# A change to a kernel

A Trainium2 kernel in Tile. Each change is traced through the code before it is run; then its result is given, and at the end why.

## The inputs

From the reference program:

~~~python
D_MODEL = 1024
BATCH = 1
SEQ = 1024
DEPTH = 2
CTX_LEN = 256
GRID_W = 64
Q_BLOCK = 128
ROPE_THETA = 10000.0
NORM_EPS = 1e-6
N_MIXERS = 2
GQA_HEADS = 16
GQA_KV_HEADS = 4
GQA_GROUP = GQA_HEADS // GQA_KV_HEADS
GQA_HEAD_DIM = 64
GQA_WIDTH = GQA_HEADS * GQA_HEAD_DIM
GQA_KV_WIDTH = GQA_KV_HEADS * GQA_HEAD_DIM
GQA_IN_COLS = 2 * GQA_KV_WIDTH + 2 * GQA_WIDTH
GQA_CTX_COLS = 2 * GQA_KV_WIDTH
MLA_HEADS = 16
MLA_NOPE = 64
MLA_ROPE = 32
MLA_V = 64
MLA_Q_LORA = 384
MLA_KV_LORA = 256
MLA_WIDTH = MLA_HEADS * MLA_V
MLA_CTX_COLS = MLA_KV_LORA + MLA_ROPE
MLA_IN_COLS = MLA_CTX_COLS + MLA_Q_LORA + MLA_WIDTH
kernel_name = "hybrid_gqa_mla_diffusion_block"
_drawn_inputs = setup_inputs
def setup_inputs(seed: int = 0) -> dict:
    key = jax.random.key(seed)
    ks = jax.random.split(key, 24)
    D = D_MODEL
    return {
        "x": _normal(ks[0], (BATCH, SEQ, D), 1.0),
        "c": _normal(ks[1], (BATCH, D), 1.0),
        "ctx": _normal(ks[2], (BATCH, CTX_LEN, D), 1.0),
        "c_ctx": _normal(ks[3], (D,), 1.0),
        "l0_w_mod": _normal(ks[4], (D, 3 * D), 0.5 * D ** -0.5),
        "l0_b_mod": _normal(ks[5], (3 * D,), 0.01),
        "l0_norm": _gain(ks[6], D),
        "l0_w_in": _normal(ks[7], (D, GQA_IN_COLS), D ** -0.5),
        "l0_q_norm": _gain(ks[8], GQA_HEAD_DIM),
        "l0_k_norm": _gain(ks[9], GQA_HEAD_DIM),
        "l0_w_out": _normal(ks[10], (GQA_WIDTH, D), GQA_WIDTH ** -0.5),
        "l1_w_mod": _normal(ks[11], (D, 3 * D), 0.5 * D ** -0.5),
        "l1_b_mod": _normal(ks[12], (3 * D,), 0.01),
        "l1_norm": _gain(ks[13], D),
        "l1_w_in": _normal(ks[14], (D, MLA_IN_COLS), D ** -0.5),
        "l1_kv_a_norm": _gain(ks[15], MLA_KV_LORA),
        "l1_w_kv_b": _normal(ks[16], (MLA_KV_LORA, MLA_HEADS * (MLA_NOPE + MLA_V)), MLA_KV_LORA ** -0.5),
        "l1_q_a_norm": _gain(ks[17], MLA_Q_LORA),
        "l1_w_q_b": _normal(ks[18], (MLA_Q_LORA, MLA_HEADS * (MLA_NOPE + MLA_ROPE)), MLA_Q_LORA ** -0.5),
        "l1_q_norm": _gain(ks[19], MLA_NOPE + MLA_ROPE),
        "l1_k_nope_norm": _gain(ks[20], MLA_NOPE),
        "l1_k_rope_norm": _gain(ks[21], MLA_ROPE),
        "l1_w_out": _normal(ks[22], (MLA_WIDTH, D), MLA_WIDTH ** -0.5),
    }
def setup_inputs(seed=0):
    import zlib
    import numpy as np
    out = dict(_drawn_inputs(seed))
    spreads = {}
    factors = {'ctx': 8.0,
     'c_ctx': 3.369,
     'l0_b_mod': 8.0,
     'l0_norm': 8.0,
     'l0_q_norm': 8.0,
     'l0_k_norm': 8.0,
     'l1_b_mod': 8.0,
     'l1_norm': 8.0,
     'l1_kv_a_norm': 8.0,
     'l1_q_a_norm': 8.0,
     'l1_w_q_b': 4.025,
     'l1_q_norm': 8.0,
     'l1_k_nope_norm': 8.0,
     'l1_k_rope_norm': 21.726}
    for name, (base, spread) in spreads.items():
        noise = np.random.default_rng([zlib.crc32(name.encode()), seed]).standard_normal(out[name].shape)
        drawn = base * np.exp(spread * noise) if base else spread * noise
        out[name] = __import__('jax').numpy.asarray(drawn.astype(out[name].dtype))
    for name, factor in factors.items():
        out[name] = (out[name] * factor).astype(out[name].dtype)
    return out
~~~

## The kernel

This version passes the check below. Parts that the changes do not touch are left out, as marked.

~~~python
from contextlib import ExitStack
import numpy as np
import concourse.bass as bass
import concourse.tile as tile
from concourse import mybir
from concourse.masks import make_identity
from concourse._compat import with_exitstack
F32 = mybir.dt.float32
F32R = mybir.dt.float32r
BF16 = mybir.dt.bfloat16
AF = mybir.ActivationFunctionType
ALU = mybir.AluOpType
AX = mybir.AxisListType
PSUM = bass.MemoryType.PSUM
DRAM = bass.MemoryType.DRAM
P = 128
D = 1024
KT = D // P
NL = 1024
NC = 256
NT = NL + NC
TL = NL // P
# ... lines 23 to 27 left out
def hybrid_kernel(ctx: ExitStack, tc: tile.TileContext, ins: dict, out: bass.AP):
    nc = tc.nc
    pe, act, dve, pool, sp = nc.tensor, nc.scalar, nc.vector, nc.gpsimd, nc.sync
    x_in = ins["x"][0]
    ctx_in = ins["ctx"][0]
    const = ctx.enter_context(tc.tile_pool(name="const", bufs=1))
# ... lines 34 to 67 left out
    def mm3(ps, lh, ll, rh, rl, ks, first=True, last=True, between=None):
        ks = list(ks)
# ... lines 70 to 75 left out
    def staged(items, *stages):
        items = list(items)
        held = {}
        for t in range(len(items) + len(stages) - 1):
            for j, stage in enumerate(stages):
                i = t - j
                if 0 <= i < len(items):
                    held[i] = stage(items[i], held.get(i))
    def later(item, held):
        return held
    def rstd_of(small, ss, n, tag):
        w = ss.shape[-1]
        ms = small.tile([P, w], F32, name=tag + "_ms", tag=tag + "_ms")
        dve.tensor_scalar(ms, ss, 1.0 / n, EPS, op0=ALU.mult, op1=ALU.add)
# ... lines 90 to 97 left out
    def sub_any(lo, a, b, share):
        lo_turn[0] += 1
        eng = dve if share and lo_turn[0] % share == 0 else pool
        eng.tensor_sub(lo, a, b)
    def load_weight(w, kt, c0, cols, share=2, slot=None, todo=None):
        a, b = slot or ring_pair()
        pitch = -(-cols // 64) * 64
        wh, wl = (t[:, : kt * pitch].rearrange("p (k n) -> p k n", n=pitch)[:, :, :cols] for t in (a, b))
        src = w[:, c0:c0 + cols].rearrange("(k p) n -> p k n", p=P)
        wid = min(cols, 1024)
        step = max(1, 1024 // cols)
        for k in range(0, kt, step):
            for c in range(0, cols, wid):
                n = min(step, kt - k)
                def piece(k=k, n=n, c=c):
                    r = rawp.tile([P, 1024], F32, name="wraw", tag="wraw")
                    rv = r[:, : n * wid].rearrange("p (k n) -> p k n", n=wid)
                    ks, cs = slice(k, k + n), slice(c, c + wid)
                    sp.dma_start(rv, src[:, ks, cs])
                    def parts():
                        for j in range(n):
                            act.copy(wh[:, k + j, cs], rv[:, j, :])
                            sub_any(wl[:, k + j, cs], rv[:, j, :], raw(wh[:, k + j, cs]), share)
                    return parts
                if todo is None:
                    piece()()
                else:
                    todo.append(piece)
        return wh, wl
    fold = const.tile([P, 2], F32, name="fold")
# ... lines 128 to 177 stand in the diff
        def __init__(self):
            self.todo = []
        def at(self, t, fn, *args):
            self.todo.append((t, len(self.todo), fn, args))
        def run(self):
            engines = mybir.EngineType
            with tc.manual_schedule(engines={engines.PE, engines.Activation, engines.DVE, engines.Pool, engines.SP}):
                for _, _, fn, args in sorted(self.todo, key=lambda e: e[:2]):
                    fn(*args)
    def norm_rows(xt, small):
        junk = small.tile([P, D], BF16, name="junk", tag="junk", bufs=1)
        ss = small.tile([P, 1], F32, name="xss", tag="xss")
        act.activation(junk, xt, AF.Square, accum_out=ss)
        rs = rstd_of(small, ss, D, "x")
        dve.tensor_scalar(xt, xt, rs, None, op0=ALU.mult)
    def modulate(l, pair, xs, hT, ps_tp, tmpp, share=2, k2s=range(KT // 2)):
        cond = 1 if pair == 4 else 0
        hh, hl = hT[cond]
        cs = slice(0, 256) if cond else slice(pair * 256, pair * 256 + 256)
        for k2 in k2s:
            t = ps_tp.tile([P, 512], F32, name="tp", tag="tp")
            for kk in range(2):
                for j in range(2):
                    k = 2 * k2 + kk
                    pe.transpose(t[:, kk * 256 + j * P: kk * 256 + (j + 1) * P], xs[j][:, k * P:(k + 1) * P], ident)
            h = tmpp.tile([P, 512], F32, name="hmod", tag="w512")
            for kk in range(2):
                k = 2 * k2 + kk
                dve.tensor_scalar(h[:, kk * 256:(kk + 1) * 256], t[:, kk * 256:(kk + 1) * 256],
                                  A[l][:, k, cond:cond + 1], Bv[l][:, k, cond:cond + 1], op0=ALU.mult, op1=ALU.add)
# ... lines 208 to 211 left out
    def h_cols(hT, tt):
        hh, hl = hT[0 if tt < TL else 1]
        cs = slice((tt % TL) * P, (tt % TL + 1) * P)
# ... lines 215 to 231 left out
    class Attention:
        def __init__(self, l, units, ops):
            self.l, self.units, self.ops = l, units, ops
            self.state = {}
            self.vcache = {}
            self.kcache = {}
            self.sm = sm_pool
            self.step = 0
            self.deferred = []
            self.totals = []
            self.turns = []
            self.started = 0
            self.done = 0
            self.todo = []
            self.last_lat = [u for u in units if u["kind"] == "lat"][-1]
# ... lines 247 to 263 left out
        def load_v(self, u):
            key, w = u["vg"], self.ops["vw"]
            if key not in self.vcache:
                v = self.vp.tile([P, TT, w], F32, name="v", tag="v")
                c0 = key[1]
# ... lines 269 to 321 left out
            ps = self.ps_s.tile([P, 1024], F32, name="st", tag="st")
# ... lines 323 to 336 left out
        def add_up(self, u, parts, last):
            s = self.state[id(u)]
            held = s.setdefault("parts", [])
# ... lines 340 to 369 left out
        def finish(self, u):
# ... lines 371 to 375 left out
            def parts(dst):
                if lat:
                    r = slice(64 * u["par"], 64 * u["par"] + 64)
                    return [(slice(64 * n, 64 * n + 64), dst[u["pair"], r, 512 * n:512 * n + 512], lambda t: t)
                            for n in range(2)]
                g = u["g"]
                return [(slice(0, P), dst[2 * g:2 * g + 2, :, NL:].rearrange("a p n -> p a n"),
                         lambda t: t.rearrange("p (a n) -> p a n", a=2))]
# ... lines 384 to 415 left out
        def run(self, lead, ahead, extra, tail):
            count = lead
            parts = None
            with tc.manual_schedule(engines={mybir.EngineType.PE, mybir.EngineType.DVE, mybir.EngineType.Activation}):
                for t, u in enumerate(self.units):
# ... lines 421 to 431 left out
                    for group in (kts[:cut], kts[cut:]):
                        if not group:
                            continue
                        end = group[-1] == kts[-1]
# ... lines 436 to 458 left out
                        if t % 2 and end:
                            if parts:
                                parts()
                            parts = extra.pop(0)() if extra else None
# ... lines 463 to 469 left out
    def fetch_o(l, tt, r, ks):
        cs = slice(tt * P, (tt + 1) * P)
# ... lines 472 to 474 left out
        for tt, r in enumerate(rs):
            fetch_o(l, tt, r, slice(0, KT - 1))
        return rs
    def out_proj(l, ws, resid, sink, nt, op, xp, gp, ps_y, first, started, by_half):
        gb = {}
        together = len(first)
        def load(tt):
            oh = op.tile([P, KT, P], F32R, name="oh", tag="oh")
            ol = op.tile([P, KT, P], F32R, name="ol", tag="ol")
            xt = xp.tile([P, D], F32, name="xt", tag="xt")
            ys = [ps_y.tile([P, 512], F32, name="y", tag="mm") for _ in range(2)]
            return oh, ol, xt, ys
        def load_x(tt, t):
            cond = 0 if tt < TL else 1
            if cond not in gb:
                gb[cond] = gp.tile([P, D], F32, name="gb", tag="gb")
# ... lines 491 to 497 left out
        def mult(t, ks, first, last):
            oh, ol, xt, ys = t
            for n in range(2):
                wh, wl = ws[n]
                mm3(ys[n], lambda k: oh[:, k, :], lambda k: ol[:, k, :],
                    lambda k: wh[:, k, :], lambda k: wl[:, k, :], ks, first, last)
        def add(tt, t):
            oh, ol, xt, ys = t
            cond = 0 if tt < TL else 1
# ... lines 507 to 516 left out
        for tt, t in enumerate(ready):
            split_o(t, first[tt], slice(0, KT - 1))
        started()
        for tt, t in enumerate(ready):
            fetch_o(l, tt, first[tt], slice(KT - 1, KT))
            split_o(t, first[tt], slice(KT - 1, KT))
        for tt, t in enumerate(ready):
# ... lines 524 to 526 left out
        for tt in range(together):
            mult(ready[tt], range(KT - 1, KT), False, True)
            add(tt, ready[tt])
        for tt in range(together, nt):
# ... lines 531 to 540 left out
    ps_mm = stP.enter_context(tc.tile_pool(name="psmm0", bufs=4, space=PSUM, reuse_waits="tile"))
    stT = ExitStack()
    ps_tp = stT.enter_context(tc.tile_pool(name="pstp0", bufs=3, space=PSUM, reuse_waits="tile"))
    ps_mod = stT.enter_context(tc.tile_pool(name="psmod0", bufs=1, space=PSUM, reuse_waits="tile"))
# ... lines 545 to 552 left out
    wk = stR.enter_context(tc.tile_pool(name="wk0", bufs=6, **right))
    tab = stR.enter_context(tc.tile_pool(name="tab0", bufs=1, **right))
    sg2 = []
    xp = stX.enter_context(tc.tile_pool(name="xp0", bufs=4, **right))
    mp = [stM.enter_context(tc.tile_pool(name="modw", bufs=1, reuse_waits="tile"))]
    plan = Plan()
    def cond_load():
        rows = wk.tile([P, 512], F32, name="condrows", tag="w512")[:16, :P]
        act.dma_start(rows[0:8, :], ins["c"][0].rearrange("(a p) -> a p", p=P))
        act.dma_start(rows[8:16, :], ins["c_ctx"].rearrange("(a p) -> a p", p=P))
        return rows
    def cols_load():
        rows = wk.tile([P, 512], F32, name="colrows", tag="w512")[:64, :P]
        for l in range(2):
            act.dma_start(rows[32 * l:32 * l + 24, :], ins[f"l{l}_b_mod"].rearrange("(a p) -> a p", p=P))
            act.dma_start(rows[32 * l + 24:32 * l + 32, :], ins[f"l{l}_norm"].rearrange("(a p) -> a p", p=P))
        return rows
    def cond_setup(rows):
        dve.reduce_sum(fold, ident.rearrange("p (j i) -> p i j", j=4)[:, 0:2, :], axis=AX.X)
        t = ps_tp.tile([P, 512], F32, name="tp", tag="tp")[:, :16]
        pe.transpose(t, rows, ident[:16, :16])
        th = const.tile([P, 16], F32, name="condth")
        act.activation(th, t, AF.Tanh, scale=0.5)
        u = const.tile([P, 16], F32, name="condu")
        dve.scalar_tensor_tensor(u, th, 1.0, t, op0=ALU.add, op1=ALU.mult)
        dve.tensor_scalar(s32[:, :, 0:2], u.rearrange("p (j k) -> p k j", k=KT), 0.5, None, op0=ALU.mult)
    def cols_setup(rows):
        t = ps_tp.tile([P, 512], F32, name="tp", tag="tp")[:, :64]
        pe.transpose(t, rows, ident[:64, :64])
# ... lines 582 to 588 stand in the diff
        def squares():
            junk = small.tile([P, D], BF16, name="junk", tag="junk", bufs=1)
            st["ss"] = small.tile([P, 1], F32, name="xss", tag="xss")
            act.activation(junk, xs[tt], AF.Square, accum_out=st["ss"])
        def root():
            st["rs"] = rstd_of(small, st["ss"], D, "x")
        def scale():
            dve.tensor_scalar(xs[tt], xs[tt], st["rs"], None, op0=ALU.mult)
        for d, fn in zip(steps, (squares, root, scale)):
            plan.at(t + d, fn)
    def mod_group(pair, g, t, ts, on_act, low, d=0.45):
        cond = 1 if pair == 4 else 0
        cs = slice(0, 256) if cond else slice(pair * 256, pair * 256 + 256)
        st = {}
        def turn():
            st["t"] = ps_tp.tile([P, 512], F32, name="tp", tag="tp")
            for kk in range(2):
                for j in range(2):
                    k = 2 * g + kk
                    pe.transpose(st["t"][:, kk * 256 + j * P: kk * 256 + (j + 1) * P],
                                 xs[2 * pair + j][:, k * P:(k + 1) * P], ident)
        def scale():
            st["h"] = wk.tile([P, 512], F32, name="hmod", tag="w512")
            for kk in range(2):
                k = 2 * g + kk
                dst, src = (v[:, kk * 256:(kk + 1) * 256] for v in (st["h"], st["t"]))
                a, b = A[0][:, k, cond:cond + 1], Bv[0][:, k, cond:cond + 1]
                if kk < on_act:
                    act.activation(dst, src, AF.Identity, scale=a, bias=b)
                else:
                    dve.tensor_scalar(dst, src, a, b, op0=ALU.mult, op1=ALU.add)
        def cast():
            st["hv"] = st["h"].rearrange("p (k n) -> p k n", k=2)
            st["hi"] = hT[cond][0][:, 2 * g:2 * g + 2, cs]
            act.copy(st["hi"], st["hv"])
        def rest():
            low.tensor_sub(hT[cond][1][:, 2 * g:2 * g + 2, cs], st["hv"], raw(st["hi"]))
        plan.at(t, turn)
        plan.at(ts, scale)
# ... lines 628 to 651 stand in the diff
        pieces, held = [], []
        def alloc():
            ws[nm] = load_weight(w_in0, KT, c0, 512, 2, todo=pieces)
        plan.at(begin, alloc)
        for i in range(4):
            plan.at(loads[i], lambda: held.append(pieces.pop(0)()))
            plan.at(splits[i], lambda i=i: held[i]())
    acc = {}
    def products(nm, tt, i):
        if i == 0:
            acc[nm, tt] = ps_mm.tile([P, 512], F32, name="mm", tag="mm")
        lh, ll = h_cols(hT, tt)
        w = ws[nm]
        mm3(acc[nm, tt], lh, ll, lambda k: w[0][:, k, :], lambda k: w[1][:, k, :], range(2 * i, 2 * i + 2), i == 0, i == 3)
    def finish_tile(nm, tt, e, nh, tabset, dst_h, dst_l, pair0, late=0):
        st = {}
        n = nh * 64
        def squares():
            st["ps"] = ps = acc.pop((nm, tt))[:, :]
            st["sq"] = wk.tile([P, 512], F32, name="sq", tag="w512")
            act.activation(st["sq"][:, :n], ps[:, :n], AF.Square)
            if nm == "kv":
                st["v"] = wk.tile([P, 512], F32, name="v0", tag="w512")
                act.copy(st["v"][:, :256], ps[:, 256:512])
# ... lines 676 to 682 stand in the diff
            st["rs"] = rstd_of(small, ss[:, :nh], 64, f"h{nh}")
            pv = ps.rearrange("p (h d) -> p h d", d=64)
            st["t1"] = t1 = wk.tile([P, 512], F32, name="t1", tag="w512")
            st["t1v"] = t1v = t1[:, :n].rearrange("p (h d) -> p h d", d=64)
            if tt < TL:
                dve.tensor_tensor(t1v, pv, cw[:, tt, :].unsqueeze(1).broadcast_to([P, nh, 64]), op=ALU.mult)
                t2 = wk.tile([P, 512], F32, name="t2", tag="w512")
                p5 = ps.rearrange("p (h a s d) -> p h a s d", a=2, s=2, d=16)
                o5 = t2[:, :n].rearrange("p (h a s d) -> p h a s d", a=2, s=2, d=16)
                sv = sw[:, tt, :].rearrange("p (a s d) -> p a s d", a=2, s=2)
                for s_ in range(2):
                    dve.tensor_tensor(o5[:, :, :, s_, :], p5[:, :, :, 1 - s_, :],
                                      sv[:, :, s_, :].unsqueeze(1).broadcast_to([P, nh, 2, 16]), op=ALU.mult)
                pool.tensor_add(t1[:, :n], t1[:, :n], t2[:, :n])
            else:
                dve.tensor_tensor(t1v, pv, w.unsqueeze(1).broadcast_to([P, nh, 64]), op=ALU.mult)
        def scale():
            dve.tensor_tensor(st["t1v"], st["t1v"], st["rs"].unsqueeze(2).broadcast_to([P, nh, 64]), op=ALU.mult)
        npair = nh // 2
        cs = slice(tt * P, (tt + 1) * P)
        def turn():
            st["tp"] = ps_tp.tile([P, 512], F32, name="tp", tag="tp")
            for j in range(npair):
                pe.transpose(st["tp"][:, j * P:(j + 1) * P], st["t1"][:, j * P:(j + 1) * P], ident)
        def parts():
            st["th"] = sg2[0].tile([P, 4, P], F32R, name="th", tag="th")
            st["tl"] = sg2[0].tile([P, 4, P], F32R, name="tl", tag="tl")
            split(st["th"][:, :npair, :], st["tl"][:, :npair, :], st["tp"][:, :npair * P].rearrange("p (a n) -> p a n", n=P))
        def store():
            for dst, src in ((dst_h, st["th"]), (dst_l, st["tl"])):
                sp.dma_start(dst[pair0:pair0 + npair, :, cs].rearrange("a p n -> p a n"), raw(src[:, :npair, :]))
# ... lines 714 to 722 left out
    def kv_tile(tt, e):
        finish_tile("kv", tt, e, 4, "k", k0h, k0l, 0)
    def q_tile(c, tt, slot):
        for i in range(4):
            plan.at(slot + i, products, f"q{c}", tt, i)
        finish_tile(f"q{c}", tt, slot + 4, 8, "q", q0h, q0l, 4 * c)
    def gate_tile(c, m, s0, slot):
        n = min(512, NT - s0)
        hs = slice(s0 % NL, s0 % NL + n)
        ms = slice(m * P, (m + 1) * P)
        step = 2 * 512 // n
        st = {}
        def part(k0):
            if k0 == 0:
# ... lines 737 to 739 left out
            mm3(st["ps"][:, :n], lambda k: w[0][:, k, ms], lambda k: w[1][:, k, ms],
                lambda k: hh[:, k, hs], lambda k: hl[:, k, hs], range(k0, k0 + step), k0 == 0, k0 + step == KT)
        def tanh():
            st["th"] = wk.tile([P, 512], F32, name="gth", tag="w512")
            act.activation(st["th"][:, :n], st["ps"][:, :n], AF.Tanh, scale=0.5)
        def times():
            th = st["th"]
            dve.scalar_tensor_tensor(th[:, :n], th[:, :n], 1.0, st["ps"][:, :n], op0=ALU.add, op1=ALU.mult)
        def store():
            sp.dma_start(sgd[0][4 * c + m, :, s0:s0 + n], st["th"][:, :n])
        for i in range(KT // step):
            plan.at(slot + i, part, i * step)
        e = slot + KT // step
        plan.at(e + 0.05, tanh)
        plan.at(e + 0.6, times)
# ... lines 755 to 827 stand in the diff
        mod_group(3, g, 25.5 + 3 * g, 26.2 + 3 * g, 2, pool)
        mod_group(4, g, 38.5 + 2 * g, 39.2 + 2 * g, 2, pool)
    for tt in (8, 9):
# ... lines 831 to 837 stand in the diff
            if tt >= 4:
                for i in range(4):
                    plan.at(slot + i, products, "kv", tt, i)
                slot += 4
                kv_tile(tt, slot)
        for tt in tts:
            q_tile(0, tt, slot)
            slot += 4
    weight("q1", 1024, 64, (64.2, 67.2, 70.2, 73.2), (69.7, 72.7, 75.7, 78.7))
    for tt in range(TT):
        q_tile(1, tt, slot)
        slot += 4
    weight("g0", 1536, 80, (84.2, 88.2, 92.2, 96.2), (90.2, 94.2, 98.2, 102.2))
    def more_room():
        stX.close()
        mp[0] = stR.enter_context(tc.tile_pool(name="modw2", bufs=1, **right))
    plan.at(46, more_room)
# ... lines 855 to 866 stand in the diff
    for m in range(2):
        for s0 in range(0, NT, 512):
            slot = gate_tile(0, m, s0, slot)
    plan.run()
    stR.close()
    stT.close()
    def l0_load(u, at):
        kp = at.kp
        g = u["g"]
        r = slice(64 * (g % 2), 64 * (g % 2) + 64)
# ... lines 877 to 889 left out
        if lat:
            h = u["h"]
            r = slice(64 * (h % 2), 64 * (h % 2) + 64)
# ... lines 893 to 895 left out
        else:
            for par in range(2):
                r = slice(64 * par, 64 * par + 64)
                cs = slice(512 * par, 512 * par + 512)
# ... lines 900 to 905 left out
    def l0_scores(s, kt):
        ks = slice(kt * P, (kt + 1) * P)
# ... lines 908 to 920 left out
    at = Attention(0, units, dict(scale=0.125, load=l0_load, scores=l0_scores, kbufs=2, qbufs=3, vw=256))
    stE = ExitStack()
    with tc.tile_pool(name="wkg0a", bufs=4, **right) as wkg:
# ... lines 924 to 930 left out
    with tc.tile_pool(name="wkg0b", bufs=2, **right) as wkg:
# ... lines 932 to 953 left out
    ps_mm = stP.enter_context(tc.tile_pool(name="psmm1", bufs=4, **rpsum))
    ps_tp = stT.enter_context(tc.tile_pool(name="pstp1", bufs=4, **rpsum))
    with ExitStack() as st:
        xp = st.enter_context(tc.tile_pool(name="xpp0", bufs=4, **right))
        gp = st.enter_context(tc.tile_pool(name="gp0", bufs=1, **right))
        wk = st.enter_context(tc.tile_pool(name="wk1a", bufs=3, **right))
# ... lines 960 to 965 left out
        def flush(upto):
            while len(hold) >= upto and hold:
                pair, xs = hold.pop(0)
                modulate(1, pair, xs, hT1, ps_tp, wk)
        xs_of = {}
        def sink0(tt, xt):
            if tt < TL:
                sp.dma_start(x1d[tt * P:(tt + 1) * P, :], xt)
            norm_rows(xt, small)
            xs_of.setdefault(tt // 2, []).append(xt)
# ... lines 976 to 983 left out
        def resid0(tt):
            return x_in[tt * P:(tt + 1) * P, :] if tt < TL else ctx_in[(tt - TL) * P:(tt - TL + 1) * P, :]
        out_proj(0, wo, resid0, sink0, TT, op, xp, gp, ps_mm, first, started0, False)
# ... lines 987 to 989 left out
    hT = hT1
    def proj1(tt, w, cols):
        ps = ps_mm.tile([P, 512], F32, name="mm", tag="mm")
        lh, ll = h_cols(hT, tt)
        mm3(ps[:, :cols], lh, ll, lambda k: w[0][:, k, :], lambda k: w[1][:, k, :], range(KT))
        return ps
    def bcast(tab, name, n):
        t = tab.tile([P, n], F32, name="bc_" + name)
# ... lines 998 to 1008 stand in the diff
    w_q = bcast(qtab, "l1_q_norm", 96)
    cosB, sinB = rope_tables(qtab)
    pad(qtab, 128)
    with ExitStack() as st:
        tab = st.enter_context(tc.tile_pool(name="tab1a", bufs=1, **right))
        pad(tab, 96)
        wk = st.enter_context(tc.tile_pool(name="wk1b", bufs=6, **right))
        sg2 = st.enter_context(tc.tile_pool(name="stg1a", bufs=2, **right))
        latp = st.enter_context(tc.tile_pool(name="latp1a", bufs=4, **right))
        small = st.enter_context(tc.tile_pool(name="sml1b", bufs=3, **right))
        w_kva = bcast(tab, "l1_kv_a_norm", 256)
        w_kr = bcast(tab, "l1_k_rope_norm", 32)
        w_kn = tab.tile([P, 1], F32, name="w_kn")
        for j in range(2):
            sp.dma_start(w_kn[64 * j:64 * j + 64, :], ins["l1_k_nope_norm"].rearrange("(d o) -> d o", o=1))
        wkvr = load_weight(w_in1, KT, 0, 288)
        wkvb = load_weight(ins["l1_w_kv_b"], 2, 0, 2048, 1)
        wkv_v = [w.rearrange("p k (h c d) -> p k h c d", c=2, d=64) for w in wkvb]
        def kv_compress(tt, _):
            ps = proj1(tt, wkvr, 288)
            ss = small.tile([P, 2], F32, name="kvss", tag="kvss")
            sq = wk.tile([P, 512], F32, name="sq", tag="w512")
# ... lines 1031 to 1033 left out
            dve.tensor_scalar(ms[:, 0:1], ss[:, 0:1], 1.0 / 256, EPS, op0=ALU.mult, op1=ALU.add)
            dve.tensor_scalar(ms[:, 1:2], ss[:, 1:2], 1.0 / 32, EPS, op0=ALU.mult, op1=ALU.add)
            rs = small.tile([P, 2], F32, name="kvrs", tag="kvrs")
            pool.tensor_tensor(rs, ms, mhalf[:, :2], op=ALU.pow)
            kn = wk.tile([P, 512], F32, name="kvn", tag="w512")
            dve.scalar_tensor_tensor(kn[:, :256], ps[:, :256], rs[:, 0:1], w_kva, op0=ALU.mult, op1=ALU.mult)
# ... lines 1040 to 1051 left out
        def kv_latent(tt, kn):
            cs = slice(tt * P, (tt + 1) * P)
            tp = ps_tp.tile([P, 512], F32, name="tp", tag="tp")
# ... lines 1055 to 1069 left out
        def kv_expand(tt, kv):
            kvh, kvl = kv
            held, todo = [], []
# ... lines 1073 to 1095 left out
        def kv_store(tt, held):
            cs = slice(tt * P, (tt + 1) * P)
            for g2 in range(2):
                kn = held[g2]
                tp = ps_tp.tile([P, 512], F32, name="tp", tag="tp")
# ... lines 1101 to 1104 left out
                tv = tp.rearrange("p (a n) -> p a n", n=P)
# ... lines 1106 to 1128 left out
    def l1_scores(s, kt):
        ks = slice(kt * P, (kt + 1) * P)
# ... lines 1131 to 1139 left out
    at = Attention(1, units, dict(scale=float(96 ** -0.5), load=l1_load, scores=l1_scores,
                                  kbufs=3, qbufs=3, vw=128))
    stE = ExitStack()
    with ExitStack() as st:
        wk = st.enter_context(tc.tile_pool(name="wk1c", bufs=8, **right))
        sg2 = st.enter_context(tc.tile_pool(name="stg1b", bufs=2, **right))
        latp = st.enter_context(tc.tile_pool(name="latp1b", bufs=3, **right))
        wqp = st.enter_context(tc.tile_pool(name="wqp", bufs=1, **right))
        small = st.enter_context(tc.tile_pool(name="sml1c", bufs=3, **right))
        tab = st.enter_context(tc.tile_pool(name="tab1c", bufs=1, **right))
# ... lines 1150 to 1153 left out
        for h in range(2):
            for s_ in range(2):
                o_ = h * 16 + s_ * 8
# ... lines 1157 to 1169 left out
        def q_latent(tt, qn):
            cs = slice(tt * P, (tt + 1) * P)
            tp = ps_tp.tile([P, 512], F32, name="tp", tag="tp")
# ... lines 1173 to 1180 left out
        def q_fetch(tt, _):
            cs = slice(tt * P, (tt + 1) * P)
# ... lines 1183 to 1187 left out
        def q_expand(tt, c, w, lat):
            qah, qal = lat
            held = []
# ... lines 1191 to 1214 left out
        def q_store(tt, c, held):
            cs = slice(tt * P, (tt + 1) * P)
            for q4 in range(2):
                h0 = 8 * c + 4 * q4
                tp = ps_tp.tile([P, 512], F32, name="tp", tag="tp")
# ... lines 1220 to 1226 left out
        wqb = [load_weight(ins["l1_w_q_b"], 3, 0, 768,
                           slot=[wqp.tile([P, 2304], F32R, name=n) for n in ("wqa1", "wqb1")])]
# ... lines 1229 to 1250 left out
    with tc.tile_pool(name="wkg1", bufs=4, **right) as wkg:
# ... lines 1252 to 1262 left out
    wo.append(load_weight(ins["l1_w_out"], KT, 512, 512, 0, todo=pieces))
# ... lines 1264 to 1269 left out
    with ExitStack() as st:
        op = st.enter_context(tc.tile_pool(name="opp1", bufs=4, **right))
        xp = st.enter_context(tc.tile_pool(name="xpp1", bufs=3, **right))
        gp = st.enter_context(tc.tile_pool(name="gp1", bufs=1, **right))
        ps_y = st.enter_context(tc.tile_pool(name="psy1", bufs=6, **rpsum))
        def sink1(tt, xt, ns=slice(0, D)):
            sp.dma_start(out[0, tt * P:(tt + 1) * P, ns], xt[:, ns])
# ... lines 1277 to 1279 left out
        out_proj(1, wo, lambda tt: x1d[tt * P:(tt + 1) * P, :], sink1, TL, op, xp, gp, ps_y, first, started1, True)
_INS = ["x", "c", "ctx", "c_ctx", "l0_w_mod", "l0_b_mod", "l0_norm", "l0_w_in", "l0_q_norm", "l0_k_norm", "l0_w_out",
        "l1_w_mod", "l1_b_mod", "l1_norm", "l1_w_in", "l1_kv_a_norm", "l1_w_kv_b", "l1_q_a_norm", "l1_w_q_b",
        "l1_q_norm", "l1_k_nope_norm", "l1_k_rope_norm", "l1_w_out"]
def _rope(rot_dim):
    f = np.float32
    row = np.repeat(np.arange(NL // 64, dtype=f), 64)
    col = np.tile(np.arange(64, dtype=f), NL // 64)
    axis = rot_dim // 2
    inv = np.power(f(10000.0), -np.arange(0, axis, 2, dtype=f) / f(axis)).astype(f)
# ... lines 1290 to 1296 stand in the diff
    nc = _bacc.Bacc("TRN2", target_bir_lowering=False, num_devices=1)
# ... lines 1298 to 1304 stand in the diff
    out = nc.dram_tensor("out_0", (1, NL, D), F32, kind="ExternalOutput").ap()
    with tile.TileContext(nc) as tc:
        hybrid_kernel(tc, aps, out)
    r = _run(nc, [arrays], core_ids=[0])
    return r.results[0]["out_0"]
~~~

## The check

Each version is built for the chip and then run in the instruction-level simulator with its race detector on. The run must end, and the outputs must be finite and agree with the reference within bounds. A version can fail by a data race, a semaphore race, a deadlock, NaN or inf, wrong values, a read of memory that it has not written, or a refusal by the build. The simulator fills memory that was never written with NaN and refuses most reads of bytes that still belong to an earlier tile. Tile gives a tile its slot at its first write; tiles of one tag take their slots in the order in which the code first writes them, while other ready work may be reordered; a deadlock over slots is found when the kernel is built.

## Change 1, to the kernel above

~~~diff
--- before.py
+++ after.py
@@ -128,50 +128,52 @@
     colsT = const.tile([P, 2, 32], F32, name="colsT")
     A = [const.tile([P, KT, 2], F32, name=f"A{i}") for i in range(2)]
     Bv = [const.tile([P, KT, 2], F32, name=f"B{i}") for i in range(2)]
-    class ModHalf:
-        def __init__(self, l, sec, half, pool_of, bufs, rowp, ps_mod, ps_tp):
-            self.l, self.sec, self.half = l, sec, half
+    class ModPart:
+        def __init__(self, l, sec, part, n, pool_of, bufs, rowp, ps_mod, ps_tp):
+            self.l, self.sec, self.part, self.n = l, sec, part, n
             self.pool_of, self.bufs, self.rowp, self.ps_mod, self.ps_tp = pool_of, bufs, rowp, ps_mod, ps_tp
             self.st = {}
-        def load(self, k):
-            c0 = self.sec * D + self.half * 512
-            self.st[k] = self.pool_of().tile([P, 512], F32, name="mraw", tag="mraw", bufs=self.bufs)
-            sp.dma_start(self.st[k], ins[f"l{self.l}_w_mod"][k * P:(k + 1) * P, c0:c0 + 512])
+        def load(self, k, m=1):
+            c0 = self.sec * D + self.part * self.n
+            t = self.pool_of().tile([P, m, self.n], F32, name="mraw", tag="mraw", bufs=self.bufs)
+            sp.dma_start(t, ins[f"l{self.l}_w_mod"][k * P:(k + m) * P, c0:c0 + self.n].rearrange("(m p) n -> p m n", p=P))
+            self.st.update({k + j: t[:, j, :] for j in range(m)})
         def mult(self, i):
             st = self.st
             if i == 0:
-                st["pm"] = self.ps_mod.tile([P, 512], F32, name="pm", tag="pm")
+                st["pm"] = self.ps_mod.tile([P, 512], F32, name="pm", tag="pm")[:, :self.n]
             for q in range(4 * i, 4 * i + 4):
                 c = 32 * (q % 4)
                 pe.matmul(st["pm"][c:c + 32, :], lhsT=s32[:, q, :], rhs=st.pop(q), start=q < 4, stop=q >= 4)
-        def rows(self):
-            self.st["row"] = self.rowp.tile([P, 512], F32, name="modrow", tag="w512")
-            (act.copy if self.half else dve.tensor_copy)(self.st["row"], self.st["pm"])
+        def rows(self, copy):
+            self.st["row"] = self.rowp.tile([P, 512], F32, name="modrow", tag="w512")[:, :self.n]
+            copy(self.st["row"], self.st["pm"])
         def end(self):
-            l, sec, half, st = self.l, self.sec, self.half, self.st
-            cs = slice(half * 512, half * 512 + 512)
+            l, sec, st, n = self.l, self.sec, self.st, self.n
+            cs = slice(self.part * n, self.part * n + n)
             if sec == 2:
-                brow = self.rowp.tile([P, 512], F32, name="modbrow", tag="w512")[:2, :]
+                brow = self.rowp.tile([P, 512], F32, name="modbrow", tag="w512")[:2, :n]
                 for r in range(2):
                     sp.dma_start(brow[r:r + 1, :],
                                  ins[f"l{l}_b_mod"][2 * D + cs.start:2 * D + cs.stop].rearrange("(o n) -> o n", o=1))
-                pg = self.ps_tp.tile([P, 512], F32, name="tp", tag="tp")[:2, :]
+                pg = self.ps_tp.tile([P, 512], F32, name="tp", tag="tp")[:2, :n]
                 pe.matmul(pg, lhsT=fold, rhs=st["row"], start=True, stop=True)
                 dve.tensor_add(brow, pg, brow)
                 sp.dma_start(gated[l][:, cs], brow)
                 return
             t = self.ps_tp.tile([P, 512], F32, name="tp", tag="tp")
-            for k in range(KT // 2):
+            nk = n // P
+            for k in range(nk):
                 pe.matmul(t[:, 2 * k:2 * k + 2], lhsT=st["row"][:, k * P:(k + 1) * P], rhs=fold, start=True, stop=True)
-            tv = t[:, :KT].rearrange("p (k j) -> p k j", j=2)
-            k0 = 4 * half
-            ks = slice(k0, k0 + 4)
-            bias = colsT[:, l, 8 * sec + k0:8 * sec + k0 + 4].unsqueeze(2).broadcast_to([P, 4, 2])
+            tv = t[:, :2 * nk].rearrange("p (k j) -> p k j", j=2)
+            k0 = nk * self.part
+            ks = slice(k0, k0 + nk)
+            bias = colsT[:, l, 8 * sec + k0:8 * sec + k0 + nk].unsqueeze(2).broadcast_to([P, nk, 2])
             if sec == 0:
                 dve.tensor_tensor(Bv[l][:, ks, :], tv, bias, op=ALU.add)
             else:
-                nw = colsT[:, l, 24 + k0:24 + k0 + 4].unsqueeze(2).broadcast_to([P, 4, 2])
-                s1 = const.tile([P, 4, 2], F32, name="mods1", tag="mods1")
+                nw = colsT[:, l, 24 + k0:24 + k0 + nk].unsqueeze(2).broadcast_to([P, nk, 2])
+                s1 = const.tile([P, 4, 2], F32, name="mods1", tag="mods1")[:, :nk, :]
                 dve.tensor_tensor(s1, tv, bias, op=ALU.add)
                 dve.scalar_tensor_tensor(A[l][:, ks, :], s1, 1.0, nw, op0=ALU.add, op1=ALU.mult)
     class Plan:
@@ -582,7 +584,10 @@
         dve.tensor_copy(colsT, t.rearrange("p (l j) -> p l j", l=2))
     xs = {}
     def x_load(tt):
-        xs[tt] = xp.tile([P, D], F32, name="xt", tag="xt")
+        if tt in (4, 5):
+            xs[tt] = mp[0].tile([P, 4, 256], F32, name="mraw", tag="mraw", bufs=4).rearrange("p k n -> p (k n)")
+        else:
+            xs[tt] = xp.tile([P, D], F32, name="xt", tag="xt")
         sp.dma_start(xs[tt], x_in[tt * P:(tt + 1) * P, :] if tt < TL else ctx_in[(tt - TL) * P:(tt - TL + 1) * P, :])
     def x_norm(tt, t, steps=(0, 1.0, 1.7)):
         st = {}
@@ -628,24 +633,24 @@
         plan.at(ts + d, cast)
         plan.at(ts + 2 * d, rest)
     tabs = {}
-    def tab_load(nm):
-        cw = tab.tile([P, TL, 64], F32, name=f"cw_{nm}")
-        sw = tab.tile([P, TL, 64], F32, name=f"sw_{nm}")
-        w = tab.tile([P, 64], F32, name=f"w_{nm}")
-        tabs[nm] = cw, sw, w
-        sp.dma_start(cw, ins["rope_cos0"].rearrange("(t p) d -> p t d", p=P))
-        sp.dma_start(sw, ins["rope_sin0"].rearrange("(t p) d -> p t d", p=P))
-        sp.dma_start(w, ins[f"l0_{nm}_norm"].rearrange("(o d) -> o d", o=1).broadcast_to([P, 64]))
+    def tab_alloc():
+        for nm in ("k", "q"):
+            t = tab.tile([P, 2, TL, 64], F32, name=f"rope_{nm}")
+            w = tab.tile([P, 64], F32, name=f"w_{nm}")
+            act.dma_start(w, ins[f"l0_{nm}_norm"].rearrange("(o d) -> o d", o=1).broadcast_to([P, 64]))
+            tabs[nm] = t[:, 0], t[:, 1], w, t
+    def tab_load():
+        sp.dma_start(tabs["q"][3], ins["rope0"].rearrange("p (a t d) -> p a t d", a=2, t=TL))
     def tab_cos(nm):
-        cw, sw, w = tabs[nm]
-        pool.tensor_mul(cw, cw, w.unsqueeze(1).broadcast_to([P, TL, 64]))
+        cw, _, w, _ = tabs[nm]
+        pool.tensor_mul(cw, tabs["q"][0], w.unsqueeze(1).broadcast_to([P, TL, 64]))
     def tab_sin(nm):
-        cw, sw, w = tabs[nm]
+        _, sw, w, _ = tabs[nm]
         for h in range(2):
             for s_ in range(2):
                 o_ = h * 32 + s_ * 16
                 i_ = h * 32 + (1 - s_) * 16
-                pool.tensor_mul(sw[:, :, o_:o_ + 16], sw[:, :, o_:o_ + 16],
+                pool.tensor_mul(sw[:, :, o_:o_ + 16], tabs["q"][1][:, :, o_:o_ + 16],
                                 w[:, i_:i_ + 16].unsqueeze(1).broadcast_to([P, TL, 16]))
     ws = {}
     def weight(nm, c0, begin, loads, splits):
@@ -676,7 +681,7 @@
         def v_store():
             sp.dma_start(vd[0][0, tt], st["v"][:, :256])
         def gains():
-            cw, sw, w = tabs[tabset]
+            cw, sw, w, _ = tabs[tabset]
             ps = st["ps"][:, :n]
             ss = small.tile([P, 8], F32, name="hss", tag="hss")
             dve.reduce_sum(ss[:, :nh], st["sq"][:, :n].rearrange("p (h d) -> p h d", d=64), axis=AX.X)
@@ -755,73 +760,76 @@
         plan.at(e + 1.3, store)
         return e
     rows = {}
-    halves = [ModHalf(0, sec, half, lambda: mp[0], 12, wk, ps_mod, ps_tp) for half in range(2) for sec in range(2)]
-    def mod_loads(b):
-        if b < 8:
-            for k in range(4 * (b % 2), 4 * (b % 2) + 4):
-                halves[b // 2].load(k)
-    def mod_mult(b):
-        halves[b // 2].mult(b % 2)
-        mod_loads(b + 3)
-    plan.at(-50, lambda: rows.update(cond=cond_load(), cols=cols_load()))
-    for b in range(2):
-        plan.at(-49, mod_loads, b)
+    parts = [[ModPart(0, sec, q, 256, lambda: mp[0], 4, wk, ps_mod, ps_tp) for q in range(4)] for sec in range(2)]
+    def us(t):
+        return (t - 22.2) / 1.4
+    def mod_load(sec, q, t):
+        for k in (0, 4):
+            plan.at(us(t), parts[sec][q].load, k, 4)
+    def mod_rows(sec, q, t):
+        m = parts[sec][q]
+        plan.at(us(t), m.mult, 0)
+        plan.at(us(t + 0.05), m.mult, 1)
+        plan.at(us(t + 0.6), m.rows, act.copy if sec else dve.tensor_copy)
+        plan.at(us(t + 1.2), m.end)
+    plan.at(us(0), lambda: rows.update(cond=cond_load(), cols=cols_load()))
+    plan.at(us(0.05), tab_alloc)
+    mod_load(0, 0, 0.1)
     for tt in range(2):
-        plan.at(-48, x_load, tt)
-    weight("kv", 0, -48, (-44.8, -44.7, 2.6, 3.8), (-20, -16, 5.0, 6.6))
-    plan.at(-46.5, mod_loads, 2)
-    plan.at(-46, lambda: cond_setup(rows["cond"]))
-    plan.at(-45.5, mod_mult, 0)
+        plan.at(us(0.2), x_load, tt)
+    mod_load(1, 0, 0.3)
+    weight("kv", 0, us(0.4), [us(t) for t in (0.4, 11.0, 16.8, 26.2)], [us(t) for t in (11.6, 18.2, 27.4, 33.65)])
+    mod_load(0, 1, 5.3)
+    plan.at(us(1), lambda: cond_setup(rows["cond"]))
+    plan.at(us(1.2), lambda: cols_setup(rows["cols"]))
+    mod_rows(0, 0, 5.2)
+    mod_load(1, 1, 10.75)
     for tt in range(2, 4):
-        plan.at(-44.6, x_load, tt)
-    plan.at(-44.5, mod_mult, 1)
-    plan.at(-45, lambda: cols_setup(rows["cols"]))
-    plan.at(-44, halves[0].rows)
-    plan.at(-43, halves[0].end)
-    for tt in range(2):
-        x_norm(tt, -42, (0.1 * tt, 0.1 * tt + 0.05, 0.1 * tt + 0.1))
-    plan.at(-22, mod_mult, 2)
-    plan.at(-21, mod_mult, 3)
-    plan.at(-18, halves[1].rows)
-    plan.at(-17, halves[1].end)
-    for g in range(2):
-        mod_group(0, g, -30, -10 + 2 * g, 1, dve)
-    for tt in range(2, 4):
-        x_norm(tt, -6, (0.1 * tt, 0.1 * tt + 0.05, 0.1 * tt + 0.1))
-    mod_group(1, 0, 2.6, 2.65, 1, dve, 0.1)
-    mod_group(1, 1, 3.3, 3.35, 1, dve, 0.1)
-    for tt in range(4):
-        for i in range(2):
-            plan.at(2 * tt + i, products, "kv", tt, i)
-            plan.at(8 + 2 * tt + i, products, "kv", tt, 2 + i)
-    for b, t in ((4, 0.3), (5, 1.3), (6, 3.6), (7, 4.6)):
-        plan.at(t, mod_mult, b)
-    plan.at(1.4, halves[2].rows)
-    plan.at(2.3, halves[2].end)
-    plan.at(4.7, halves[3].rows)
-    plan.at(5.6, halves[3].end)
-    mod_group(0, 2, 3.7, 5.7, 2, dve, 0.1)
-    mod_group(0, 3, 4.5, 6.0, 2, dve, 0.2)
-    mod_group(1, 2, 6.5, 7.0, 2, dve)
-    mod_group(1, 3, 7.5, 8.0, 2, dve)
+        plan.at(us(11.1), x_load, tt)
+    x_norm(0, us(6.45), (0, 0.8, 1.3))
+    x_norm(1, us(7.6), (0, 0.8, 1.3))
+    mod_rows(1, 0, 10.3)
+    mod_load(0, 2, 14.6)
+    mod_group(0, 0, us(10.4), us(12.3), 1, dve)
+    mod_group(0, 1, us(12.4), us(19.2), 1, dve)
+    mod_rows(0, 1, 14.4)
+    mod_load(1, 2, 16.7)
+    mod_rows(1, 1, 16.6)
+    mod_load(0, 3, 23.3)
+    x_norm(2, us(20.4), (0, 0.8, 1.3))
+    x_norm(3, us(21.5), (0, 0.8, 1.3))
+    mod_rows(0, 2, 23.2)
+    mod_load(1, 3, 26.1)
+    mod_group(1, 0, us(23.7), us(24.0), 1, dve)
+    mod_group(1, 1, us(24.1), us(25.2), 1, dve)
+    mod_rows(1, 2, 26.0)
+    mod_group(0, 2, us(27.3), us(28.0), 1, dve)
+    mod_group(1, 2, us(29.0), us(30.0), 2, dve)
+    mod_rows(0, 3, 29.5)
+    mod_rows(1, 3, 32.3)
+    mod_group(0, 3, us(33.6), us(34.2), 1, dve)
+    mod_group(1, 3, us(35.0), us(35.6), 2, dve)
+    plan.at(us(26.3), tab_load)
+    for g, times in enumerate(((14.3, 15.1, 25.2, 26.6), (20.5, 21.9, 28.0, 29.4), (30.8, 32.2, 33.6, 35.0),
+                               (36.4, 37.8, 39.2, 40.6))):
+        for tt in range(4):
+            plan.at(us(times[tt]), products, "kv", tt, g)
     def context_room():
         stM.close()
         cxt = st0.enter_context(tc.tile_pool(name="hctx0", bufs=1, reuse_waits="tile"))
         hT[1] = (cxt.tile([P, KT, NC], F32R, name="hhc"), cxt.tile([P, KT, NC], F32R, name="hlc"))
         sg2.append(stR.enter_context(tc.tile_pool(name="stg0", bufs=2, reuse_waits="tile")))
-    plan.at(9, context_room)
-    plan.at(2.7, tab_load, "k")
-    plan.at(3.9, tab_cos, "k")
-    plan.at(3.95, tab_sin, "k")
-    weight("q0", 512, 7, (7.1, 8.1, 9.1, 12.5), (12.1, 13.1, 14.1, 20.5))
+    plan.at(15.7, context_room)
+    plan.at(us(35), tab_cos, "k")
+    plan.at(us(35.1), tab_sin, "k")
+    weight("q0", 512, 7, (9.2, 9.3, 9.4, 12.5), (12.1, 13.1, 14.1, 20.5))
     for tt in (4, 5):
-        plan.at(4.55, x_load, tt)
-        x_norm(tt, 7.9 + 0.9 * (tt - 4), (0, 0.9, 1.6))
-    plan.at(3.85, tab_load, "q")
-    plan.at(5.1, tab_cos, "q")
-    plan.at(5.15, tab_sin, "q")
+        plan.at(us(29.7), x_load, tt)
+        x_norm(tt, 10.7 + 0.9 * (tt - 4), (0, 0.9, 1.6))
+    plan.at(13, tab_cos, "q")
+    plan.at(16, tab_sin, "q")
     for tt in (6, 7):
-        plan.at(7.6, x_load, tt)
+        plan.at(9.45, x_load, tt)
         x_norm(tt, 19.2 + 2 * (tt - 6), (0, 1, 3))
     for g in range(4):
         mod_group(2, g, 12.5 + g, 12.9 + g, 2, (dve, pool)[g % 2])
@@ -831,7 +839,7 @@
         plan.at(15.7, x_load, tt)
         x_norm(tt, 30 + 3 * (tt - 8), (0, 1, 3))
     for tt in range(4):
-        kv_tile(tt, (10, 12.7, 15.4, 18.1)[tt])
+        kv_tile(tt, (11.6, 13.2, 15.4, 17.7)[tt])
     slot = 16
     for tts in (range(6), range(6, TT)):
         for tt in tts:
@@ -855,12 +863,12 @@
     at_step = 47.6
     for l, sec in ((0, 2), (1, 0), (1, 1), (1, 2)):
         for half in range(2):
-            mh = ModHalf(l, sec, half, lambda: mp[0], 8, wk, ps_mod, ps_tp)
+            mh = ModPart(l, sec, half, 512, lambda: mp[0], 8, wk, ps_mod, ps_tp)
             for k in range(KT):
                 plan.at(at_step + k, mh.load, k)
             for b in range(2):
                 plan.at(at_step + 4 * b + 6.1, mh.mult, b)
-            plan.at(at_step + 10.2, mh.rows)
+            plan.at(at_step + 10.2, mh.rows, act.copy if half else dve.tensor_copy)
             plan.at(at_step + 12.1, mh.end)
             at_step += 8
     weight("g1", 2048, 120, (120.2, 122.2, 124.2, 127.2), (125.2, 127.1, 129.2, 132.2))
@@ -998,11 +1006,9 @@
         sp.dma_start(t, ins[name].rearrange("(o d) -> o d", o=1).broadcast_to([P, n]))
         return t
     def rope_tables(tab):
-        cosB = tab.tile([P, TL, 32], F32, name="cosB")
-        sinB = tab.tile([P, TL, 32], F32, name="sinB")
-        sp.dma_start(cosB, ins["rope_cos1"].rearrange("(t p) d -> p t d", p=P))
-        sp.dma_start(sinB, ins["rope_sin1"].rearrange("(t p) d -> p t d", p=P))
-        return cosB, sinB
+        t = tab.tile([P, 2, TL, 32], F32, name="ropeB")
+        sp.dma_start(t, ins["rope1"].rearrange("p (a t d) -> p a t d", a=2, t=TL))
+        return t[:, 0], t[:, 1]
     stQ = ExitStack()
     qtab = stQ.enter_context(tc.tile_pool(name="tab1b", bufs=1, **right))
     w_qa = bcast(qtab, "l1_q_a_norm", 384)
@@ -1290,7 +1296,8 @@
     ar, ac = row[:, None] * inv[None, :], col[:, None] * inv[None, :]
     ang = np.concatenate([ar, ar, ac, ac], axis=-1).astype(f)
     sign = np.repeat(np.array([-1, 1, -1, 1], dtype=f), rot_dim // 4)
-    return np.cos(ang).astype(f), (np.sin(ang) * sign).astype(f)
+    t = np.stack([np.cos(ang).astype(f), (np.sin(ang) * sign).astype(f)])
+    return np.ascontiguousarray(t.reshape(2, TL, P, rot_dim).transpose(2, 0, 1, 3).reshape(P, -1))
 def kernel(**inputs):
     import concourse.bacc as _bacc
     from concourse.bass_utils import run_bass_kernel_spmd as _run
@@ -1298,7 +1305,7 @@
     arrays, aps = {}, {}
     feed = {name: np.ascontiguousarray(inputs[name]) for name in _INS}
     for i, d in enumerate((64, 32)):
-        feed[f"rope_cos{i}"], feed[f"rope_sin{i}"] = _rope(d)
+        feed[f"rope{i}"] = _rope(d)
     for name, a in feed.items():
         arrays[f"in_{name}"] = a
         aps[name] = nc.dram_tensor(f"in_{name}", a.shape, mybir.dt.from_np(a.dtype), kind="ExternalInput").ap()
~~~

### Trace

**Step 1. Inventory.**
- `ModHalf` becomes `ModPart` with width `n`. `load` fills `[P, m, n]` tiles of tag `mraw`; `mult`, `rows` and `end` use `[:, :n]` views of `pm`, `w512` and `tp`, with `nk = n // P`.
- `x_load` puts xs[4] and xs[5] into `mraw` tiles of `mp[0]`, not `xp`.
- `tab_load` becomes `tab_alloc` plus one DMA into the q table; the k table is derived from q's raw table.
- `gains` unpacks four fields.
- The opening plan is re-timed through `us(t) = (t - 22.2) / 1.4`; `context_room` moves 9 → 15.7; x_norm(4, 5), x_load(6, 7), kv_tile and the q0 loads are re-timed.
- Later users call `ModPart(..., 512, ...)` with an explicit copy function.
- `rope_tables` and `_rope` use one packed array.

**Step 2. ModPart shapes.** For n = 256, part q=3: `cs` = 768:1024, `nk` = 2, `k0` = 6, `ks` = 6:8, bias columns 8·sec+6 to 8·sec+8, norm columns 30:32. The `tp` view is 4 columns, seen as (2,2). For n = 512, nk = 4 and k0 = 0 or 4, as before. In `mult`, q 0..3 start and q 4..7 stop on quadrant q % 4, and each `first_mm` clears only its own bank × quadrant, as the Trainium skill's PSUM page says. The shapes agree.

**Step 3. Do four `mraw` slots suffice?** Each `mod_load` makes two tiles. Times in us units: (0,0) 0.1, (1,0) 0.3, full. (0,1) loads at 5.3, after mults at 5.2 and 5.25. (1,1) 10.75 after 10.35; (0,2) 14.6 after 14.45; (1,2) 16.7 after 16.65; (0,3) 23.3 after 23.25; (1,3) 26.1 after 26.05. xs[4] and xs[5] come at 29.7, after (0,3)'s mults at 29.5 and 29.55. Every allocation follows the last reader of the slot it needs. `pm` with one buffer: each `rows` at +0.6 precedes the next mult. No cycle arises here.

**Step 4. `tp`, three buffers.** The longest hold is group (0,1), 12.4 to 19.2; `end` tiles at 15.6 and 17.8 come and go beside it. Group (1,1), 24.1 to 25.2, overlaps `end` at 24.4. Two at once at most in the printed opening.

**Step 5. Are A and Bv ready at each `scale`?** Ends: (1,0) 11.5 against scale 12.3; (1,1) 17.8 against 19.2; (1,2) 27.2 against 28.0; (1,3) 33.5 against 34.2. The (0,q) ends are earlier still. Groups (1,0) and (1,1) scale at 24.0 and 25.2, long after. Ready in each case.

**Step 6. Are x tiles normalised before `turn`?** The steps of `x_norm` are in plan units, so 1.3 is 1.82 us. x0 scales at 8.27, x1 at 9.42, turn at 10.4. x2 at 22.22, x3 at 23.32, turn at 23.7. Good for the first four.

For 4 and 5: `x_norm(tt, 10.7 + 0.9 * (tt - 4), (0, 0.9, 1.6))`. x4 scales at 12.3. x5 starts at 11.6, root at 12.5, scale at 13.2. The unchanged line is `mod_group(2, g, 12.5 + g, 12.9 + g, 2, ...)`, so g=0's `turn` is issued at 12.5. `Plan.run` sorts by time and traces in that order, so the transposes of xs[5], columns 0:256, are recorded before the in-place multiply by rs. Tile orders the multiply behind that read. Tokens 640..767 thus get unnormalised channels 0..255: finite, off by a few percent (x is near unit variance), and then amplified through q and k norms scaled by 8. That is a wrong-value fault.

**Step 7. Are hT high and low written before `products`?** `mod_group` has `d=0.45` and plans `plan.at(ts + d, cast)` and `plan.at(ts + 2 * d, rest)`. Both are plan units: 0.63 and 1.26 us. The new calls drop the old `0.1`.
- Group (0,0): ts 12.3, rest 13.56; products tt 0 at 14.3. Good.
- Group (0,1): 19.2, rest 20.46; products 20.5. Good, by 0.04.
- Group (1,0): 24.0, rest 25.26; products tt=2, g=0 at 25.2.

In plan units the last is us(24.0) + 0.9 = 1.2857 + 0.9 = 2.1857, against us(25.2) = 2.1429. The product comes first in the sorted list. `cast` at 24.63 precedes it, so the high part exists.

`products("kv", 2, 0)` takes `lh, ll = h_cols(hT, 2)`, columns 256:384 of both tiles, and calls `mm3` for k 0 and 1. The only printed writer of `hT[0][1][:, 0:2, 256:512]` is the `rest` of group (1,0), traced later. Tile makes dependencies from trace order, so the subtraction becomes a write after the read, and the matmul reads bytes nobody has filled.

Could another line have filled them? Group (0,0) writes columns 0:256 only. The body of `mm3` and the allocation of hT are left out, but `ll` is passed for the split product, and no printed line clears hT. Products tt=3 at 26.6 follows `rest`.

**Step 8. Remaining groups.** (1,1): rest 26.46, products 28.0. (0,2): 29.26 against 30.8. (1,2): 31.26 against 33.6. (0,3): 35.46 against 36.4. (1,3): 36.86 against 39.2. Only (1,0) is out of order.

**Step 9. Weights.** The kv splits at 11.6, 18.2, 27.4, 33.65 precede products at 14.3, 20.5, 30.8, 36.4. These are in order.

**Step 10. Tables.** `_rope` reshapes to (2, TL, P, d), transposes to (P, 2, TL, d) and flattens; the view `p (a t d)` matches. The q table loads at 26.3, k's cos and sin read it at 35 and 35.1, and q's in-place products run at 13 and 16 in plan units (us 40.4 and 44.6), after k's reads. The first q finish starts at 20. The k table's sin blocks are all four written. Correct.

**Step 11. x slots and `context_room`.** x6 and x7 at 9.45 follow turn (0,3) at us(33.6) = 8.14; x8 and x9 follow turn (1,3) at 9.14. xs[4] and xs[5] are last read at 15.5, before `stM.close()` at 15.7. `sg2[0]` is used by the `parts` of kv tile 0 with e = 11.6; its offset is in lines left out, so this is undecided.

**Step 12. Weighing.** Two ordering faults stand. The earlier one is the low part of group (1,0): the TensorE read at 2.1429 precedes its writer at 2.1857 on every schedule, since the plan traces the read first and Tile orders the subtraction behind it. The simulator should stop there or see NaN spread from it. The unscaled xs[5] would only matter afterwards, as wrong values. The forecast is a read of never-written memory.

Verdict before the run: it reads memory that it has not written, or goes out of bounds (chance of passing: 4 in 100).

### Result

The version read memory that it had not written, or went out of bounds.

~~~text
RuntimeError: Attempt to read data for sbuf tensor hl_119 (id: 16) accessed memory that's uninitialized
~~~

## Trying a fix

Step 7 found it: `hl_119` is the low half `hT[0][1]`, read by `products("kv", 2, 0)` at 2.1429, before group (1,0)'s `rest` at 2.1857. A repair must put `rest` first. Step 6's late scaling of xs[5] (13.2 against 12.5) is mended too.

~~~diff
--- before.py
+++ after.py
@@ -801,5 +801,5 @@
     mod_rows(0, 2, 23.2)
     mod_load(1, 3, 26.1)
-    mod_group(1, 0, us(23.7), us(24.0), 1, dve)
+    mod_group(1, 0, us(23.7), us(24.0), 1, dve, 0.2)
     mod_group(1, 1, us(24.1), us(25.2), 1, dve)
     mod_rows(1, 2, 26.0)
@@ -826,5 +826,5 @@
     for tt in (4, 5):
         plan.at(us(29.7), x_load, tt)
-        x_norm(tt, 10.7 + 0.9 * (tt - 4), (0, 0.9, 1.6))
+        x_norm(tt, 9.9 + 0.9 * (tt - 4), (0, 0.9, 1.6))
     plan.at(13, tab_cos, "q")
     plan.at(16, tab_sin, "q")
~~~

Group (1,0) now casts at 1.4857 and subtracts at 1.6857, ahead of the product at 2.1429. xs[5] is scaled at 12.4, ahead of the transposes at 12.5, and the spacing of both norms stays. No tile or byte is added, and the `xss` order is unchanged. The failing version was built, so `sg2[0]` existed at its first use. The remaining risk is a third ordering fault in lines left out. Chance of passing: 86 in 100.

The patched version passed the check.

The pass confirms that the patch cures the low-half read; the patched version was not run on a chip. It gives up slack: group (1,0)'s scale, cast and subtraction now stand 0.2 apart, not 0.45. The earlier `x_norm` hunk puts xs[5]'s scaling before its transposes by the code, but no run tested it alone. That `hl_119` is `hT[0][1]` was stated as fact, though the allocation is left out; it is likely.

## Why change 1 failed

`run` sorts by time and calls each function in that order, and Tile takes its dependencies from that order, so a writer planned after its reader can only be ordered behind it. In the passing kernel `mod_group(1, 0, 2.6, 2.65, 1, dve, 0.1)` planned `rest` at 2.85, before the product at 4. On a chip (not run) the matmul would add whatever lies in those bytes to K and V of that tile.

The trace in hindsight. The forecast was right, and step 7 decided it. Step 10 is false in "The first q finish starts at 20". With `slot = 16`, kv tiles 4 and 5 take slots 16 to 23, the first `q_tile` has slot 24 and its finish starts at 28; 20 is the kv finish of tile 4. The order concluded there is unaffected.

The second fault, step 6, recounts from the code, but no run shows it: the failing version stopped earlier, and the patched version mended both orders at once. Step 11 left `sg2[0]` undecided on left-out lines. The first result already settles it: `sg2` is an empty list until `context_room` appends to it, so a `parts` called before 15.7 would have raised an IndexError while the kernel was traced, and this version was built and reached the simulator.

To carry over. When a hand-timed plan is rescaled, convert every offset, default arguments included, to one unit and compare each last write with its first reader, group by group. Here an unscaled `2 * d` passed its reader by 0.06 on the us scale.
